# A change to a kernel

A Trainium2 kernel in Tile. Each change is traced through the code before it is run; then its result is given, and at the end why.

## The inputs

From the reference program:

~~~python
D_MODEL = 1024
BATCH = 1
SEQ = 512
DEPTH = 1
FOX_HEADS = 8
FOX_HEAD_DIM = 64
FOX_WIDTH = FOX_HEADS * FOX_HEAD_DIM
FOX_Q_BLOCK = 128
MOBA_HEADS = 8
MOBA_HEAD_DIM = 64
MOBA_WIDTH = MOBA_HEADS * MOBA_HEAD_DIM
MOBA_BLOCK = 256
MOBA_TOPK = 3
MOBA_Q_CHUNK = 16
MLSTM_HEADS = 4
MLSTM_QK_DIM = 64
MLSTM_V_DIM = 128
MLSTM_QK_WIDTH = MLSTM_HEADS * MLSTM_QK_DIM
MLSTM_V_WIDTH = MLSTM_HEADS * MLSTM_V_DIM
MLSTM_CHUNK = 64
MLSTM_CONV = 4
N_BRANCHES = 3
BRANCH_WIDTH = 512
RMS_EPS = 1e-6
NEG = -1e30
SPLIT_SIZES = (
    FOX_WIDTH, FOX_WIDTH, FOX_WIDTH, FOX_WIDTH, FOX_HEADS,
    MOBA_WIDTH, MOBA_WIDTH, MOBA_WIDTH, MOBA_WIDTH,
    2 * MLSTM_QK_WIDTH, MLSTM_V_WIDTH, MLSTM_V_WIDTH, MLSTM_V_WIDTH,
    MLSTM_HEADS, MLSTM_HEADS,
    N_BRANCHES * D_MODEL,
)
IN_WIDTH = int(sum(SPLIT_SIZES))
SPLIT_POINTS = tuple(int(v) for v in np.cumsum(SPLIT_SIZES)[:-1])
kernel_name = "hybrid_fox_moba_mlstm_gated_parallel"
_drawn_inputs = setup_inputs
def setup_inputs(seed: int = 0) -> dict:
    key = jax.random.key(seed)
    ks = jax.random.split(key, 12)
    f32 = jnp.float32
    x = jax.random.normal(ks[0], (BATCH, SEQ, D_MODEL), f32)
    norm_g = 1.0 + 0.02 * jax.random.normal(ks[1], (DEPTH, D_MODEL), f32)
    w_in = jax.random.normal(ks[2], (DEPTH, D_MODEL, IN_WIDTH), f32) * D_MODEL ** -0.5
    fox_b_f = (jnp.linspace(1.0, 4.0, FOX_HEADS, dtype=f32)[None, :]
               + 0.05 * jax.random.normal(ks[3], (DEPTH, FOX_HEADS), f32))
    mlstm_conv_w = jax.random.normal(ks[4], (DEPTH, MLSTM_CONV, 2 * MLSTM_QK_WIDTH), f32) * MLSTM_CONV ** -0.5
    mlstm_b_i = 0.1 * jax.random.normal(ks[5], (DEPTH, MLSTM_HEADS), f32)
    mlstm_b_f = (jnp.linspace(3.0, 6.0, MLSTM_HEADS, dtype=f32)[None, :]
                 + 0.05 * jax.random.normal(ks[6], (DEPTH, MLSTM_HEADS), f32))
    mlstm_head_g = 1.0 + 0.02 * jax.random.normal(ks[7], (DEPTH, MLSTM_V_WIDTH), f32)
    w_branch = jax.random.normal(ks[8], (DEPTH, N_BRANCHES, BRANCH_WIDTH, D_MODEL), f32) * BRANCH_WIDTH ** -0.5
    w_out = jax.random.normal(ks[9], (DEPTH, D_MODEL, D_MODEL), f32) * (0.5 * D_MODEL ** -0.5)
    final_norm_g = 1.0 + 0.02 * jax.random.normal(ks[10], (D_MODEL,), f32)
    return {"x": x, "norm_g": norm_g, "w_in": w_in, "fox_b_f": fox_b_f,
            "mlstm_conv_w": mlstm_conv_w, "mlstm_b_i": mlstm_b_i, "mlstm_b_f": mlstm_b_f,
            "mlstm_head_g": mlstm_head_g, "w_branch": w_branch, "w_out": w_out,
            "final_norm_g": final_norm_g}
def setup_inputs(seed=0):
    import zlib
    import numpy as np
    out = dict(_drawn_inputs(seed))
    spreads = {}
    factors = {'norm_g': 7.118, 'mlstm_b_i': 8.0, 'mlstm_head_g': 8.0, 'final_norm_g': 2.92}
    for name, (base, spread) in spreads.items():
        noise = np.random.default_rng([zlib.crc32(name.encode()), seed]).standard_normal(out[name].shape)
        drawn = base * np.exp(spread * noise) if base else spread * noise
        out[name] = __import__('jax').numpy.asarray(drawn.astype(out[name].dtype))
    for name, factor in factors.items():
        out[name] = (out[name] * factor).astype(out[name].dtype)
    return out
~~~

## The kernel

This version passes the check below.

~~~python
from contextlib import ExitStack
import concourse.bass as bass
import concourse.tile as tile
from concourse import mybir
from concourse.masks import make_identity
from concourse._compat import with_exitstack
F32 = mybir.dt.float32
F32R = mybir.dt.float32r
AF = mybir.ActivationFunctionType
ALU = mybir.AluOpType
PSUM = bass.MemoryType.PSUM
DRAM = bass.MemoryType.DRAM
P = 128
S = 512
D = 1024
NB = S // P
KD = D // P
HD = 64
BW = 512
KB = BW // P
UC = 256
Q = 32
DEEP = 4
EPS = 1e-6
NEG = -1e30
BIG = 3e38
W_RAW = 2
W_SPLIT = 3
AHEAD = 3
FETCH = 5
UNIT = 6 * KD * S
A_Q, A_K, A_V, A_Z, A_F = 0, 512, 1024, 1536, 2048
B_Q, B_K, B_V, B_Z = 2056, 2568, 3080, 3592
C_QK, C_V, C_O, C_Z, C_I, C_F = 4104, 4616, 5128, 5640, 6152, 6156
GATES = 6160
R_CF, R_CI, R_AF = 0, 32, 64
LO = 8
NR = R_AF + 8
@with_exitstack
def hybrid_kernel(ctx: ExitStack, tc: tile.TileContext, x, norm_g, w_in, fox_b_f, mlstm_conv_w,
                  mlstm_b_i, mlstm_b_f, mlstm_head_g, w_branch, w_out, final_norm_g, out):
    nc = tc.nc
    x, out = x[0], out[0]
    w_in_v = w_in[0].rearrange("(k p) c -> p k c", p=P)
    w_out_v = w_out[0].rearrange("(k p) c -> p k c", p=P)
    w_br_v = [w_branch[0, n].rearrange("(k p) c -> p k c", p=P) for n in range(3)]
    const = ctx.enter_context(tc.tile_pool(name="const", bufs=1))
    hn_pool = ctx.enter_context(tc.tile_pool(name="hn", bufs=1))
    wpool = ctx.enter_context(tc.tile_pool(name="w", bufs=1))
    ypool = ctx.enter_context(tc.tile_pool(name="y", bufs=1))
    ev = ctx.enter_context(tc.tile_pool(name="ev", bufs=4))
    small = ctx.enter_context(tc.tile_pool(name="small", bufs=8))
    dram = ctx.enter_context(tc.tile_pool(name="scratch", bufs=1, space=DRAM))
    ps_pj = ctx.enter_context(tc.tile_pool(name="ps_pj", bufs=3, space=PSUM))
    ps_s = ctx.enter_context(tc.tile_pool(name="ps_s", bufs=2, space=PSUM))
    ps_t = ctx.enter_context(tc.tile_pool(name="ps_t", bufs=2, space=PSUM))
    ps_o = ctx.enter_context(tc.tile_pool(name="ps_o", bufs=1, space=PSUM))
    def split(hi, lo, src, scale=1.0):
        nc.scalar.activation(hi, src, AF.Copy, scale=scale)
        if scale == 1.0:
            nc.vector.tensor_tensor(lo, src, hi.bitcast(F32), ALU.subtract)
        else:
            nc.vector.scalar_tensor_tensor(lo, src, scale, hi.bitcast(F32), op0=ALU.mult, op1=ALU.subtract)
    deep = [False]
    class Unit:
        def __init__(self, view, c0, nk=KD, pool=None):
            self.view, self.c0, self.nk, self.pool = view, c0, nk, pool
            self.halves = [None] * (nk // 4)
            self.raws = [None] * (nk // 4)
        def fetch(self, h):
            raw = wpool.tile([P, 4, UC], F32, name="w_raw", bufs=W_RAW)
            (nc.gpsimd if deep[0] else nc.sync).dma_start(raw, self.view[:, 4 * h:4 * h + 4, self.c0:self.c0 + UC])
            self.raws[h] = raw
        def load(self, h, eng=None):
            if self.halves[h] is not None:
                return
            if self.raws[h] is None:
                self.fetch(h)
            pool, bufs = (self.pool or split_pool)[0]
            raw = self.raws[h]
            hi = pool.tile([P, 4, UC], F32R, name="w_hi", bufs=bufs)
            lo = pool.tile([P, 4, UC], F32R, name="w_lo", bufs=bufs)
            nc.scalar.activation(hi, raw, AF.Copy)
            (eng or nc.vector).tensor_tensor(lo, raw, hi.bitcast(F32), ALU.subtract)
            self.halves[h] = hi, lo
    class Piece:
        def __init__(self, j, first, add, chain=None):
            self.j, self.first, self.add, self.chain = j, first, add, chain
            self.halves, self.raws = [None], [None]
        def src(self, r, c):
            k = 4 * r + 2 * self.j
            return w_out_v[:, k:k + 2, c * BW:(c + 1) * BW]
        def fetch(self, h):
            if self.first is None:
                raw = self.chain.raws[0]
            else:
                pool, name, bufs = (wpool, "w_raw", W_RAW) if self.chain is None else self.chain[0]
                raw = pool.tile([P, 4, UC], F32, name=name, bufs=bufs)
                nc.sync.dma_start(wide(raw), self.src(*self.first))
            for q in self.add:
                nc.gpsimd.dma_start(wide(raw), self.src(*q), accum_op=ALU.add)
            self.raws[0] = raw
        load = Unit.load
        pool = None
    def wide(t):
        return t.rearrange("p (k a) c -> p k (a c)", k=2)
    split_pool = [(wpool, W_SPLIT)]
    queue = []
    look = [1, 1]
    def ahead(u, h):
        i = queue.index((u, h))
        for w, hw in queue[i:i + look[0]]:
            w.load(hw)
        for w, hw in queue[i + look[0]:i + look[1]]:
            if w.raws[hw] is None:
                w.fetch(hw)
    def proj_cols(u, act_hi, act_lo, evac):
        banks = [ps_pj.tile([P, S], F32, name="pj") for _ in range(2)]
        for h in range(u.nk // 4):
            ahead(u, h)
            hi, lo = u.halves[h]
            for b in range(2):
                cs = slice(b * P, b * P + P)
                bank = banks[b]
                for kk in range(4):
                    k = 4 * h + kk
                    nc.tensor.matmul(bank, hi[:, kk, cs], act_hi(k), start=k == 0, stop=False)
                    nc.tensor.matmul(bank, hi[:, kk, cs], act_lo(k), start=False, stop=False)
                    nc.tensor.matmul(bank, lo[:, kk, cs], act_hi(k), start=False, stop=k == u.nk - 1)
                    if k == u.nk - 1:
                        evac(b, bank)
                    yield 3 * S
    def proj_rows(u, act_hi, act_lo, evac, per=2):
        for tp in range(NB // per):
            bank = ps_pj.tile([P, per, UC], F32, name="pj")
            for t in range(per):
                tb = per * tp + t
                reg = bank[:, t]
                ts_ = slice(tb * P, tb * P + P)
                for h in range(2):
                    ahead(u, h)
                    hi, lo = u.halves[h]
                    for kk in range(4):
                        k = 4 * h + kk
                        nc.tensor.matmul(reg, act_hi(k)[:, ts_], hi[:, kk], start=k == 0, stop=False)
                        nc.tensor.matmul(reg, act_hi(k)[:, ts_], lo[:, kk], start=False, stop=False)
                        nc.tensor.matmul(reg, act_lo(k)[:, ts_], hi[:, kk], start=False, stop=k == KD - 1)
                        if k == KD - 1 and t == per - 1:
                            evac(tp, bank)
                        yield 3 * UC
    def run(*mains):
        for m in mains:
            for _ in m:
                pass
    def weave(mains, total, side, part=1.0):
        done, at = 0, 0
        for m in mains:
            for cost in m:
                at += cost
                while done < len(side) and at * len(side) >= part * total * (done + 1):
                    side[done]()
                    done += 1
        for f in side[done:]:
            f()
    ident = const.tile([P, P], F32, name="ident")
    make_identity(nc, ident)
    eps_t = const.tile([P, 1], F32, name="eps_t")
    nc.gpsimd.memset(eps_t, EPS)
    mhalf = const.tile([P, 1], F32, name="mhalf")
    nc.gpsimd.memset(mhalf, -0.5)
    ones_r = const.tile([P, P], F32R, name="ones_r")
    nc.vector.tensor_scalar(ones_r, ident, 0.0, 1.0, op0=ALU.mult, op1=ALU.add)
    h_hi = hn_pool.tile([P, KD, S], F32R, name="h_hi")
    h_lo = hn_pool.tile([P, KD, S], F32R, name="h_lo")
    hh = lambda k: h_hi[:, k]
    hl = lambda k: h_lo[:, k]
    a_col = const.tile([P, NB, 4], F32, name="a_col")
    NGV = KB + 4 * KB
    gv = const.tile([P, NGV], F32, name="gv")
    gv4 = const.tile([P, KB], F32, name="gv4")
    scr = dram.tile([16, S], F32, name="scr")
    scr_r = dram.tile([4, S], F32, name="scr_r")
    merged = hn_pool.tile([P, KD, S], F32, name="merged")
    phase = ExitStack()
    att = phase.enter_context(tc.tile_pool(name="att", bufs=1))
    def new_bias():
        return att.tile([P, S], F32, name="bias", bufs=4)
    b_f = const.tile([NR, 1], F32, name="b_f")
    nc.vector.memset(b_f, 0.0)
    w_f = ev.tile([P, S], F32, name="ev")[:, 0:KD * 16].rearrange("p (k c) -> p k c", c=16)
    ctx.enter_context(tc.manual_schedule(engines={mybir.EngineType.PE}))
    def gate_rows():
        w_fs = att.tile([P, KD, NR + LO], F32R, name="ptl1", bufs=2)
        nc.vector.tensor_scalar(w_fs, h_hi[:, :, S - NR - LO:S].bitcast(F32), 0.0, None, op0=ALU.mult)
        for c, r, n in ((4, R_CF, 4), (0, R_CI, 4), (8, R_AF, 8)):
            split(w_fs[:, :, r:r + n], w_fs[:, :, r + LO:r + LO + n], w_f[:, :, c:c + n])
        fps = ps_pj.tile([P, S], F32, name="pj")
        for k in range(KD):
            nc.tensor.matmul(fps[0:NR + LO], w_fs[:, k], hh(k), start=k == 0, stop=False)
            nc.tensor.matmul(fps[0:NR + LO], w_fs[:, k], hl(k), start=False, stop=k == KD - 1)
        pre, shifted, lg, ones_s = (new_bias() for _ in range(4))
        cum = ev.tile([P, S], F32, name="ev")
        nc.scalar.activation(pre[0:NR + LO], fps[0:NR + LO], AF.Copy)
        nc.sync.dma_start(shifted[0:NR], pre[LO:LO + NR])
        nc.vector.scalar_tensor_tensor(pre[0:NR], pre[0:NR], b_f, shifted[0:NR], op0=ALU.add, op1=ALU.add)
        nc.scalar.activation(lg[0:NR], pre[0:NR], AF.Abs)
        nc.scalar.activation(lg[0:NR], lg[0:NR], AF.Exp, scale=-1.0)
        nc.scalar.activation(lg[0:NR], lg[0:NR], AF.Ln, bias=1.0)
        nc.vector.scalar_tensor_tensor(lg[0:NR], pre[0:NR], 0.0, lg[0:NR], op0=ALU.min, op1=ALU.subtract)
        nc.gpsimd.memset(ones_s, 1.0)
        nc.vector.tensor_tensor_scan(cum[0:NR], ones_s[0:NR], lg[0:NR], 0.0, op0=ALU.mult, op1=ALU.add)
        af = slice(R_AF, R_AF + 8)
        nc.scalar.activation(lg[af], cum[af], AF.Copy, scale=-1.0)
        nc.sync.dma_start(scr[0:8], lg[af])
        a_row, nm, em = shifted[0:4], ones_s[0:4], lg[0:4]
        nc.scalar.activation(a_row, pre[R_CI:R_CI + 4], AF.Copy)
        nc.vector.tensor_tensor(a_row, a_row, cum[0:4], ALU.subtract)
        nc.vector.tensor_tensor_scan(nm, a_row, a_row, 0.0, op0=ALU.max, op1=ALU.max)
        nc.vector.tensor_scalar(nm, nm, -1.0, None, op0=ALU.mult)
        nc.sync.dma_start(scr[8:12], nm)
        nc.vector.tensor_tensor(em, nm, cum[0:4], ALU.subtract)
        nc.scalar.activation(em, em, AF.Exp)
        nc.sync.dma_start(scr[12:16], em)
        def columns():
            aps = ps_o.tile([P, S], F32, name="po")
            for b in range(NB):
                nc.tensor.transpose(aps[:, 4 * b:4 * b + 4], a_row[:, b * P:(b + 1) * P], ident[0:4, 0:4])
            nc.vector.tensor_copy(a_col, aps[:, 0:4 * NB].rearrange("p (b h) -> p b h", h=4))
        return columns
    def rows(e):
        return slice(HD * e, HD * e + HD), slice(HD - HD * e, P - HD * e)
    def make_q(src, scale, name):
        res = []
        for e in range(2):
            r, o = rows(e)
            t = stk.tile([P, S], F32R, name=name)
            nc.scalar.activation(t[r], src[r], AF.Copy, scale=scale)
            nc.vector.scalar_tensor_tensor(t[o], src[r], scale, t[r].bitcast(F32),
                                           op0=ALU.mult, op1=ALU.subtract)
            res.append(t)
        return res
    def make_k(src, scale, name):
        res = []
        for e in range(2):
            r, o = rows(e)
            th = stk.tile([P, S], F32R, name=name + "h")
            tl = stk.tile([P, S], F32R, name=name + "l")
            nc.scalar.activation(th[r], src[r], AF.Copy, scale=scale)
            nc.vector.scalar_tensor_tensor(tl[r], src[r], scale, th[r].bitcast(F32),
                                           op0=ALU.mult, op1=ALU.subtract)
            nc.gpsimd.dma_start(th[o].bitcast(F32), th[r].bitcast(F32))
            nc.gpsimd.dma_start(tl[o].bitcast(F32), tl[r].bitcast(F32))
            res.append((th, tl))
        return res
    def silu2(bank, tag="zs"):
        z = att.tile([P, S], F32, name=tag, bufs=4)
        t = ev.tile([P, S], F32, name="ev")
        nc.scalar.activation(t, bank, AF.Tanh, scale=0.5)
        nc.vector.scalar_tensor_tensor(z, t, 1.0, bank, op0=ALU.add, op1=ALU.mult)
        return z
    def new_y():
        return (ypool.tile([P, S], F32R, name="y_hi", bufs=6),
                ypool.tile([P, S], F32R, name="y_lo", bufs=6))
    class Group:
        def __init__(self, g, cq, ck, cv, cz, bias, ys):
            self.g, self.bias, self.ys = g, bias, ys
            self.q, self.k, self.z = [], [], []
            self.u = {n: Unit(w_in_v, c + g * UC) for n, c in (("q", cq), ("k", ck), ("v", cv), ("z", cz))}
        def units(self, order):
            return [self.u[n] for n in order]
        def mains(self, order):
            return [getattr(self, "proj_" + n)() for n in order]
        def proj_q(self):
            def evac(b, bank):
                self.q += make_q(bank, HD ** -0.5, "sq_")
            yield from proj_cols(self.u["q"], hh, hl, evac)
        def proj_k(self):
            def evac(b, bank):
                self.k += make_k(bank, 1.0, "sk_")
            yield from proj_cols(self.u["k"], hh, hl, evac)
        def proj_z(self):
            yield from proj_cols(self.u["z"], hh, hl, lambda b, bank: self.z.append(silu2(bank)))
        def proj_v(self):
            self.v = att.tile([P, NB, 2, 2 * P], F32R, name="v", bufs=2)
            def evac(tp, bank):
                src = bank.rearrange("p t (r a b) -> p (t r) a b", r=2, b=HD)
                v = self.v[:, 2 * tp:2 * tp + 2].rearrange("p t r c -> p (t r) c")
                hi = v.rearrange("p r (a b) -> p r a b", b=HD)[:, :, 0:4:3, :]
                lo = v[:, :, HD:3 * HD].rearrange("p r (a b) -> p r a b", b=HD)
                nc.scalar.activation(hi, src, AF.Copy)
                nc.vector.tensor_tensor(lo, src, hi.bitcast(F32), ALU.subtract)
            yield from proj_rows(self.u["v"], hh, hl, evac)
        def scores(self, n):
            h, half = divmod(n, 2)
            if half == 0:
                self.bt = self.bias(4 * self.g + h)
            whole, diag = self.bt
            kh, kl = self.k[h]
            self.pr[n] = []
            for i in (2 * half, 2 * half + 1):
                w = (i + 1) * P
                sp = ps_s.tile([P, S], F32, name="sp")
                qs = self.q[h][:, i * P:(i + 1) * P]
                nc.tensor.matmul(sp[:, :w], qs, kh[:, :w], start=True, stop=False)
                nc.tensor.matmul(sp[:, :w], qs, kl[:, :w], start=False, stop=True)
                if half:
                    pr = att.tile([P, S], F32, name="pr", bufs=2)
                else:
                    if i == 0:
                        pr0 = att.tile([P, 2, 2 * P], F32, name="pr0")
                    pr = pr0[:, i]
                nmax = small.tile([P, 1], F32, name="nmax")
                if diag is None:
                    nc.vector.tensor_tensor_reduce(pr[:, :w], sp[:, :w], whole[:, S - w:S], -1.0, BIG,
                                                   ALU.add, ALU.min, nmax)
                else:
                    dmax = small.tile([P, 1], F32, name="dmax") if i else nmax
                    ds_ = slice(w - P, w)
                    nc.vector.tensor_tensor_reduce(pr[:, ds_], sp[:, ds_], diag[:, ds_], -1.0, BIG,
                                                   ALU.add, ALU.min, dmax)
                    if i:
                        nc.vector.tensor_tensor_reduce(pr[:, :w - P], sp[:, :w - P], whole[:, :w - P], -1.0,
                                                       dmax, ALU.add, ALU.min, nmax)
                den = small.tile([P, 1], F32, name="den")
                nc.scalar.activation(pr[:, :w], pr[:, :w], AF.Exp, bias=nmax, scale=-1.0, accum_out=den)
                rden = small.tile([P, 1], F32, name="rden")
                nc.vector.reciprocal(rden, den)
                nc.scalar.activation(pr[:, :w], pr[:, :w], AF.Copy, scale=rden)
                self.pr[n].append(pr)
        def transposes(self, n):
            half = n % 2
            c = (4 * half + 3) * Q
            pth = att.tile([P, 4, c], F32R, name=f"pth{half}", bufs=1)
            ptl = att.tile([P, 4, c], F32R, name=f"ptl{half}", bufs=2)
            tr = att.tile([P, 4, c], F32, name=f"tr{half}")
            at = 0
            for pr in self.pr.pop(n):
                nj = 2 * half + 1 + (at > 0)
                nc.vector.transpose(tr[:, :, at:at + nj * Q].rearrange("p b (j k) -> p b j k", k=Q),
                                    pr[:, :nj * P].rearrange("p (j b k) -> p b j k", b=4, k=Q))
                at += nj * Q
            raw = ptl.bitcast(F32)
            turned = dram.tile([4, Q, 4, c], F32, name=f"turned{half}", bufs=2)
            nc.sync.dma_start(turned.rearrange("a k b c -> (a k) b c"), tr)
            for b in range(4):
                nc.sync.dma_start(raw[b * Q:(b + 1) * Q], turned[:, :, b].rearrange("a k c -> k a c"))
            nc.scalar.activation(pth, raw, AF.Copy)
            nc.vector.tensor_tensor(ptl, raw, pth.bitcast(F32), ALU.subtract)
            self.pt[n] = pth, ptl
        def values(self, n):
            h, half = divmod(n, 2)
            p, e = divmod(h, 2)
            pth, ptl = self.pt.pop(n)
            if half == 0:
                self.po = ps_o.tile([P, S], F32, name="po")
            po = self.po
            last = 2 * half + 1
            n0 = last * Q
            for j in range(last + 1):
                o0 = P if j == last else 0
                reg = po[:, half * 2 * P + o0:(half + 1) * 2 * P]
                vj = self.v[:, j, p, e * P:e * P + P]
                for t in (pth, ptl):
                    if j == last:
                        src = t[:, :, n0 + j * Q:n0 + (j + 1) * Q]
                    else:
                        src = bass.AP(t.tensor, t.offset + j * Q, [t.ap[0], [n0, 2], t.ap[1], [1, Q]])
                    nc.tensor.matmul(reg, vj, src, start=j == 0 and t is pth, stop=j == last and t is ptl)
            if half == 1:
                r, o = rows(e)
                if e == 0:
                    self.comb = ev.tile([P, S], F32, name="ev")
                comb = self.comb
                nc.scalar.activation(comb[r], po[o], AF.Copy)
                nc.vector.tensor_tensor(comb[r], po[r], comb[r], ALU.add)
                if e == 1:
                    nc.vector.scalar_tensor_tensor(comb, comb, 0.5, self.z[p], op0=ALU.mult, op1=ALU.mult)
                    y = new_y()
                    split(y[0], y[1], comb)
                    self.ys.append(y)
        def side(self):
            self.pr, self.pt = {}, {}
            steps = []
            for n in range(8 + DEEP):
                if n < 8:
                    steps.append(lambda n=n: self.scores(n))
                if 0 < n < 9:
                    steps.append(lambda n=n: self.transposes(n - 1))
                if n >= DEEP:
                    steps.append(lambda n=n: self.values(n - DEEP))
            return steps
    def row_bcast(row):
        t = new_bias()
        nc.gpsimd.dma_start(t, scr[row:row + 1, :].partition_broadcast(P))
        return t
    def add_mask(t, sign):
        d = new_bias()
        nc.gpsimd.affine_select(out=d.rearrange("p (a b) -> p a b", b=P), in_=t.rearrange("p (a b) -> p a b", b=P),
                                pattern=[[0, NB], [-sign, P]], compare_op=ALU.is_ge, fill=NEG, base=0,
                                channel_multiplier=sign)
        return d
    def fox_bias(h):
        whole = row_bcast(h)
        return whole, add_mask(whole, 1)
    def moba_bias(h):
        t = new_bias()
        nc.gpsimd.iota(t, pattern=[[1, S]], base=P - S, channel_multiplier=-1,
                       allow_small_or_imprecise_dtypes=True)
        nc.gpsimd.affine_select(out=t, in_=t, pattern=[[-1, S]], compare_op=ALU.is_ge,
                                fill=NEG, base=S - P, channel_multiplier=1)
        nc.vector.tensor_scalar(t, t, 2.0 ** -(h + 1), None, op0=ALU.mult)
        return t, None
    class Merge:
        def __init__(self, n, ys, emit):
            self.ys, self.emit = ys, emit
            self.g = [Unit(w_in_v, GATES + n * D + u * UC) for u in range(D // UC)]
            self.b = [Unit(w_br_v[n], u * UC, KB) for u in range(D // UC)]
        def units(self):
            return [u for pair in zip(self.g, self.b) for u in pair]
        def main(self):
            for u in range(D // UC):
                ts_ = []
                def gate(b, bank):
                    t = ev.tile([P, S], F32, name="ev")
                    nc.scalar.activation(t, bank, AF.Tanh, scale=0.5)
                    ts_.append(t)
                yield from proj_cols(self.g[u], hh, hl, gate)
                yield from proj_cols(self.b[u], lambda k: self.ys[k][0], lambda k: self.ys[k][1],
                                     lambda b, bank: self.emit(2 * u + b, ts_[b], bank))
    def emit_first(d, t, b):
        nc.vector.scalar_tensor_tensor(merged[:, d], t, 1.0, b, op0=ALU.add, op1=ALU.mult)
    def emit_add(d, t, b):
        nc.vector.scalar_tensor_tensor(t, t, 1.0, b, op0=ALU.add, op1=ALU.mult)
        nc.vector.tensor_tensor(merged[:, d], merged[:, d], t, ALU.add)
    def fold(t, out):
        u, v = slice(0, HD), slice(HD, P)
        nc.vector.tensor_tensor(t[u], t[u], t[v], ALU.add)
        nc.scalar.activation(out[u], t[u], AF.Copy)
        nc.vector.tensor_tensor(out[v], t[u], out[u].bitcast(F32), ALU.subtract)
        return out
    class Mlstm:
        def __init__(self, ys):
            self.ys = ys
            self.q, self.k, self.v, self.o, self.z = [], [], [], [], []
            self.u = {n + str(i): Unit(w_in_v, c + i * UC) for i in range(2)
                      for n, c in (("x", C_QK), ("v", C_V), ("o", C_O), ("z", C_Z))}
        def units(self, order):
            return [self.u[n] for n in order]
        def mains(self, order):
            return [getattr(self, "proj_" + n[0])(int(n[1])) for n in order]
        def proj_x(self, i):
            def evac(b, bank):
                blk = 2 * i + b
                wv = lambda j: gv[:, KB + j * KB + blk:KB + j * KB + blk + 1]
                acc = ev.tile([P, S], F32, name="ev")
                nc.scalar.activation(acc, bank, AF.Copy, scale=wv(3))
                for j in (2, 1, 0):
                    sh = 3 - j
                    nc.vector.scalar_tensor_tensor(acc[:, sh:], bank[:, :S - sh], wv(j), acc[:, sh:],
                                                   op0=ALU.mult, op1=ALU.add)
                t = ev.tile([P, S], F32, name="ev")
                nc.scalar.activation(t, acc, AF.Tanh, scale=0.5)
                nc.vector.scalar_tensor_tensor(acc, t, 1.0, acc, op0=ALU.add, op1=ALU.mult)
                if i == 0:
                    self.q += make_k(acc, 0.5, "sk_")
                else:
                    self.k += make_q(acc, 0.5 * HD ** -0.5, "sq_")
            yield from proj_cols(self.u[f"x{i}"], hh, hl, evac)
        def proj_v(self, i):
            v = att.tile([P, NB, 2, 2 * P], F32R, name="v", bufs=2)
            self.v.append(v)
            def evac(tp, bank):
                vt = v[:, 2 * tp:2 * tp + 2].rearrange("p t r c -> p (t r) c")
                split(vt[:, :, 0:P], vt[:, :, P:2 * P], bank.rearrange("p t (r c) -> p (t r) c", r=2))
            yield from proj_rows(self.u[f"v{i}"], hh, hl, evac)
        def proj_o(self, i):
            def evac(b, bank):
                t = att.tile([P, S], F32, name="so", bufs=4)
                nc.scalar.activation(t, bank, AF.Tanh, scale=0.5)
                self.o.append(t)
            yield from proj_cols(self.u[f"o{i}"], hh, hl, evac)
        def proj_z(self, i):
            yield from proj_cols(self.u[f"z{i}"], hh, hl, lambda b, bank: self.z.append(silu2(bank)))
        def weights(self, m):
            h, j = divmod(m, NB)
            if j == 0:
                self.nmb = row_bcast(8 + h)
                self.nmd = add_mask(self.nmb, -1)
            nmb, nmd = self.nmb, self.nmd
            qh, ql = self.q[h]
            t0 = j * P
            n = S - t0
            ks = self.k[h][:, t0:t0 + P]
            sp = ps_s.tile([P, S], F32, name="sp")
            nc.tensor.matmul(sp[:, :n], ks, qh[:, t0:], start=True, stop=False)
            nc.tensor.matmul(sp[:, :n], ks, ql[:, t0:], start=False, stop=True)
            w = att.tile([P, S], F32, name="pr", bufs=2)
            bias = a_col[:, j, h:h + 1]
            nc.scalar.activation(w[:, 0:P], nmd[:, t0:t0 + P], AF.Exp, bias=bias)
            if n > P:
                nc.scalar.activation(w[:, P:n], nmb[:, t0 + P:], AF.Exp, bias=bias)
            nc.vector.tensor_tensor(w[:, :n], sp[:, :n], w[:, :n], ALU.mult)
            wh = att.tile([P, S], F32R, name=("pth1", "wh")[m % 2], bufs=(1, 1)[m % 2])
            wl = att.tile([P, S], F32R, name="ptl1", bufs=2)
            split(wh[:, :n], wl[:, :n], w[:, :n])
            self.w[m] = wh, wl
            if j == 0:
                self.sum = ev.tile([P, S], F32, name="ev")
                nc.gpsimd.tensor_copy(self.sum, w)
            else:
                nc.vector.tensor_tensor(self.sum[:, t0:], self.sum[:, t0:], w[:, :n], ALU.add)
            if j == NB - 1:
                self.sums[h] = fold(self.sum, att.tile([P, S], F32R, name="tr1"))
        def values(self, m):
            h, j = divmod(m, NB)
            t0 = j * P
            n = S - t0
            wh, wl = self.w.pop(m)
            if j == 0:
                self.num = ps_o.tile([P, S], F32, name="po")
            num = self.num
            v = self.v[h // 2]
            vh, vl = v[:, j, h % 2, 0:P], v[:, j, h % 2, P:2 * P]
            nc.tensor.matmul(num[:, t0:], vh, wh[:, :n], start=j == 0, stop=False)
            nc.tensor.matmul(num[:, t0:], vh, wl[:, :n], start=False, stop=False)
            nc.tensor.matmul(num[:, t0:], vl, wh[:, :n], start=False, stop=j == NB - 1)
            if j == NB - 1:
                den = ps_t.tile([P, S], F32, name="pt")
                nc.tensor.matmul(den, ones_r, self.sums.pop(h), start=True, stop=True)
                nc.scalar.activation(self.dall[32 * h:32 * h + 32], den[32 * h:32 * h + 32], AF.Abs)
                u = self.o[h]
                nc.vector.scalar_tensor_tensor(u, u, 1.0, num, op0=ALU.add, op1=ALU.mult)
                sq = ev.tile([P, S], F32, name="ev")
                nc.scalar.activation(sq, u, AF.Square, scale=0.5)
                self.sq = fold(sq, att.tile([P, S], F32R, name="pr0"))
        def squares(self, h):
            ms = ps_t.tile([P, S], F32, name="pt")
            nc.tensor.matmul(ms, ones_r, self.sq, start=True, stop=True)
            hr = slice(32 * h, 32 * h + 32)
            nc.scalar.activation(self.msall[hr], ms[hr], AF.Copy, scale=1.0 / P)
        def finish(self):
            dall = self.dall
            em_all = new_bias()
            for h in range(4):
                nc.sync.dma_start(em_all[32 * h:32 * h + 32], scr[12 + h:13 + h].partition_broadcast(32))
            nc.vector.tensor_tensor(dall, dall, em_all, ALU.max)
            nc.vector.scalar_tensor_tensor(dall, dall, EPS, dall, op0=ALU.mult, op1=ALU.mult)
            nc.vector.tensor_tensor(dall, dall, self.msall, ALU.add)
            nc.scalar.activation(dall, dall, AF.Sqrt)
            nc.vector.reciprocal(dall, dall)
            for h in range(4):
                nc.sync.dma_start(scr_r[h:h + 1], dall[32 * h:32 * h + 1])
            for h in range(4):
                u = self.o[h]
                r = new_bias()
                nc.sync.dma_start(r, scr_r[h:h + 1].partition_broadcast(P))
                nc.vector.scalar_tensor_tensor(u, u, gv4[:, h:h + 1], self.z[h], op0=ALU.mult, op1=ALU.mult)
                nc.vector.tensor_tensor(u, u, r, ALU.mult)
                y = new_y()
                split(y[0], y[1], u)
                self.ys.append(y)
        def side(self):
            self.w, self.sums = {}, {}
            def start():
                self.dall, self.msall = new_bias(), new_bias()
                self.weights(0)
            steps = [start]
            for m in range(4 * NB):
                h, j = divmod(m, NB)
                if m + 1 < 4 * NB:
                    steps.append(lambda m=m: self.weights(m + 1))
                steps.append(lambda m=m: self.values(m))
                if j == 1 and h:
                    steps.append(lambda h=h: self.squares(h - 1))
            steps += [lambda: None] * 2
            steps.append(lambda: self.squares(3))
            steps.append(self.finish)
            return steps
    ys_a, ys_b, ys_c = [], [], []
    fox = [Group(g, A_Q, A_K, A_V, A_Z, fox_bias, ys_a) for g in range(2)]
    moba = [Group(g, B_Q, B_K, B_V, B_Z, moba_bias, ys_b) for g in range(2)]
    mlstm = Mlstm(ys_c)
    merge_a = Merge(0, ys_a, emit_first)
    merge_c = Merge(2, ys_c, emit_add)
    m_order = ("o0", "o1", "v0", "z0", "x0", "x1", "v1", "z1")
    room = [[], [], [], []]
    own = [Piece(j, (0, 0), [(1, 0)], room[j]) for j in range(2)]
    lone = [Piece(j, (1, 1), [], room[2 + j]) for j in range(2)]
    two = [Piece(j, None, [(1, 1)], own[j]) for j in range(2)]
    pieces = ([own[0], lone[0], own[1], lone[1]] + two
              + [Piece(j, None, [(1, 0)], lone[j]) for j in range(2)]
              + [Piece(j, None, [(0, 1)], two[j]) for j in range(2)]
              + [Piece(j, (0, 0), []) for j in range(2)] + [Piece(j, (0, 1), []) for j in range(2)])
    def emit_last(d, t, b):
        emit_add(d, t, b)
        if d % 2:
            combine(d // 2)
        if d in (2, 4):
            for w in pieces[d - 2:d]:
                w.fetch(0)
    merge_b = Merge(1, ys_b, emit_last)
    order = (fox[0].units("vqkz") + fox[1].units("vzqk") + mlstm.units(m_order) + merge_a.units()
              + moba[0].units("vqkz") + moba[1].units("vzqk") + merge_c.units())
    order += merge_b.units()
    queue_out = [(w, 0) for w in pieces]
    queue += [(u, h) for u in order for h in range(u.nk // 4)] + queue_out
    def prologue():
        with tc.tile_pool(name="init", bufs=1) as init:
            first, second = fox[0].u["v"], fox[0].u["q"]
            warm = init.tile([P, 1], F32, name="warm")
            idle = init.tile([P, S], F32R, name="idle")
            nc.vector.memset(idle.bitcast(F32), 0.0)
            spin = ps_s.tile([P, S], F32, name="sp")
            def keep_busy(n):
                for _ in range(n):
                    nc.tensor.matmul(spin, idle[:, 0:P], idle, start=True, stop=True)
            xs = [init.tile([P, D], F32, name=f"x{t}") for t in range(NB)]
            g8, sel = init.tile([KD, P], F32, name="g8"), init.tile([P, KD, P], F32R, name="sel")
            g8s = init.tile([P, P], F32R, name="g8s")
            one, two = slice(0, KD), slice(32, 32 + KD)
            g8v = norm_g[0].rearrange("(k p) -> k p", p=P)
            for t in range(NB):
                nc.sync.dma_start(xs[t], x[t * P:(t + 1) * P])
                if t < 2:
                    first.fetch(t)
            g_in = [ps_o.tile([P, BW], F32, name="po"), ps_pj.tile([P, BW], F32, name="pj")]
            by_hand = ExitStack()
            by_hand.enter_context(tc.manual_schedule(engines={
                mybir.EngineType.Activation, mybir.EngineType.DVE, mybir.EngineType.Pool}))
            nc.scalar.dma_start(g8, g8v)
            nc.vector.memset(g8s.bitcast(F32), 0.0)
            nc.vector.tensor_tensor(sel, ident[:, 0:KD, None].to_broadcast([P, KD, P]),
                                    ident[:, 32:32 + KD, None].to_broadcast([P, KD, P]), ALU.add)
            nc.scalar.activation(warm, eps_t, AF.Square)
            nc.scalar.activation(g8s[one], g8, AF.Copy)
            nc.vector.tensor_tensor(g8s[two], g8, g8s[one].bitcast(F32), ALU.subtract)
            def spread(c):
                for kk in range(4):
                    k = 4 * c + kk
                    reg = g_in[c][:, kk * P:(kk + 1) * P]
                    nc.tensor.matmul(reg, sel[:, k], g8s, start=True, stop=True)
            keep_busy(7)
            spread(0)
            keep_busy(0)
            spread(1)
            keep_busy(1)
            for h in range(2):
                second.fetch(h)
            gr = merged[0:NGV, KD - 1, 0:P]
            nc.sync.dma_start(w_f[:, :, 0:8], w_in_v[:, :, C_I:C_I + 8])
            nc.sync.dma_start(w_f[:, :, 8:16], w_in_v[:, :, A_F:A_F + 8])
            nc.sync.dma_start(b_f[R_CF:R_CF + 4], mlstm_b_f.rearrange("o h -> h o"))
            nc.sync.dma_start(b_f[R_CI:R_CI + 4], mlstm_b_i.rearrange("o h -> h o"))
            nc.sync.dma_start(b_f[R_AF:R_AF + 8], fox_b_f.rearrange("o h -> h o"))
            nc.sync.dma_start(gr[0:KB], mlstm_head_g[0].rearrange("(k p) -> k p", p=P))
            nc.sync.dma_start(gr[KB:NGV], mlstm_conv_w[0].rearrange("j (k p) -> (j k) p", p=P))
            ss = init.tile([P, NB], F32, name="ss")
            rstd = init.tile([P, NB], F32, name="rstd")
            def square(t):
                sq = merged[:, 0:2].rearrange("p a b -> p (a b)")
                nc.scalar.activation(sq, xs[t], AF.Square, accum_out=ss[:, t:t + 1])
            def stat(t):
                st, rt = ss[:, t:t + 1], rstd[:, t:t + 1]
                nc.vector.tensor_scalar(st, st, 1.0 / D, EPS, op0=ALU.mult, op1=ALU.add)
                nc.gpsimd.tensor_tensor(rt, st, mhalf, ALU.pow)
            def normalise(t):
                rt = rstd[:, t:t + 1]
                for c in range(2):
                    hs = slice(c * BW, (c + 1) * BW)
                    nc.vector.scalar_tensor_tensor(xs[t][:, hs], xs[t][:, hs], rt, g_in[c],
                                                   op0=ALU.mult, op1=ALU.mult)
            def transpose(t):
                cs = slice(t * P, (t + 1) * P)
                for kp, (pool, name) in enumerate(((ps_t, "pt"), (ps_s, "sp"))):
                    tp = pool.tile([P, S], F32, name=name)
                    for kk in range(4):
                        k = 4 * kp + kk
                        nc.tensor.transpose(tp[:, kk * P:(kk + 1) * P], xs[t][:, k * P:(k + 1) * P], ident)
                    ks_ = slice(4 * kp, 4 * kp + 4)
                    split(h_hi[:, ks_, cs], h_lo[:, ks_, cs], tp.rearrange("p (k q) -> p k q", q=P))
            proj = fox[0].proj_v()
            def halves_of(n):
                for _ in range(n * KD // 2):
                    next(proj)
            square(0)
            stat(0)
            normalise(0)
            first.load(0)
            square(1)
            stat(1)
            transpose(0)
            normalise(1)
            halves_of(1)
            first.load(1)
            square(2)
            stat(2)
            transpose(1)
            halves_of(1)
            normalise(2)
            square(3)
            stat(3)
            halves_of(1)
            normalise(3)
            transpose(2)
            halves_of(1)
            transpose(3)
            second.load(0)
            halves_of(2)
            second.load(1)
            look[:] = AHEAD, FETCH
            by_hand.close()
            gps = ps_o.tile([P, S], F32, name="po")
            nc.tensor.transpose(gps[:, 0:NGV], gr, ident[0:NGV, 0:NGV])
            nc.vector.tensor_copy(gv, gps[:, 0:NGV])
            nc.vector.tensor_scalar(gv4, gv[:, 0:KB], 0.25, None, op0=ALU.mult)
            run(proj)
    prologue()
    stk = phase.enter_context(tc.tile_pool(name="stk", bufs=4))
    deep[0] = True
    a_columns = gate_rows()
    run(*fox[0].mains("qkz"))
    a_columns()
    weave(fox[1].mains("vzqk"), 4 * UNIT, fox[0].side(), 0.85)
    weave(mlstm.mains(m_order), 8 * UNIT, fox[1].side(), 0.6)
    deep[0] = False
    weave([merge_a.main()] + moba[0].mains("vqkz"), 10 * UNIT, mlstm.side(), 0.75)
    deep[0] = True
    weave(moba[1].mains("vzqk"), 4 * UNIT, moba[0].side(), 0.85)
    weave([merge_c.main()], 6 * UNIT, moba[1].side())
    phase.close()
    deep[0] = False
    fin = ctx.enter_context(tc.tile_pool(name="fin", bufs=1))
    m = [(fin.tile([P, 4, 2 * P], F32R, name=f"m_hi{n}"), fin.tile([P, 4, 2 * P], F32R, name=f"m_lo{n}"))
         for n in range(7)]
    for j, r in enumerate(room):
        r.append((fin, f"sum{j}", 1))
    def combine(u, late=1):
        j = u % 2
        lo, hi = slice(0, 2 * P), slice(2 * P, S)
        d0, d1 = merged[:, 2 * j:2 * j + 2], merged[:, 4 + 2 * j:6 + 2 * j]
        if u < 2:
            parts = ((0, d0[:, :, hi], d0[:, :, lo], 0.5), (5, d0[:, :, hi], None, -0.5))
        else:
            parts = ((1, d1[:, :, lo], None, 0.5), (2, d1[:, :, hi], d1[:, :, lo], 0.5),
                     (3, d0[:, :, hi], d1[:, :, lo], 0.5), (4, d0[:, :, hi], d1[:, :, hi], 0.5),
                     (6, d0[:, :, lo], d1[:, :, lo], 0.5))
        for n, a, b, scale in parts[2:] if late == 2 else parts[:2] if u == 3 else parts:
            src = a
            if b is not None:
                src = ev.tile([P, S], F32, name="ev").rearrange("p (k q) -> p k q", k=2)
                nc.vector.tensor_tensor(src, a, b, ALU.subtract)
            split(m[n][0][:, 2 * j:2 * j + 2], m[n][1][:, 2 * j:2 * j + 2], src, scale)
    xr = fin.tile([P, NB, D], F32, name="xr")
    nc.sync.dma_start(xr, x.rearrange("(t p) d -> p t d", p=P))
    g_bc = [new_y()[0].bitcast(F32) for _ in range(2)]
    for c in range(2):
        nc.sync.dma_start(g_bc[c], final_norm_g[c * BW:(c + 1) * BW].partition_broadcast(P))
    run(merge_b.main())
    fss = fin.tile([P, NB, 2], F32, name="fss")
    frs = fin.tile([P, NB], F32, name="frs")
    def partial(n, w, j, t, bank, start):
        hi, lo = [wide(h) for h in w.halves[0]]
        for kk in range(2):
            k = 2 * j + kk
            ah, al = (a[:, k, t * P:(t + 1) * P] for a in m[n])
            more = dict(skip_group_check=not start)
            nc.tensor.matmul(bank, ah, hi[:, kk], start=start and k == 0, stop=False, **more)
            nc.tensor.matmul(bank, ah, lo[:, kk], start=False, stop=False, **more)
            nc.tensor.matmul(bank, al, hi[:, kk], start=False, stop=k == 3, **more)
    def product(n, at, banks, start, then):
        for j in range(2):
            ahead(pieces[at + j], 0)
            for t in range(2):
                partial(n, pieces[at + j], j, t, banks[t], start)
                if j == 1:
                    then(t)
    def total(bank, half, t, c, op):
        xt = xr[:, 2 * half + t, c * BW:(c + 1) * BW]
        nc.vector.tensor_tensor(xt, xt, bank, op)
    def square(tb, c):
        sq = ev.tile([P, S], F32, name="ev")
        nc.scalar.activation(sq, xr[:, tb, c * BW:(c + 1) * BW], AF.Square, scale=D ** -0.5,
                             accum_out=fss[:, tb, c:c + 1])
    def gain(tb, c):
        xt = xr[:, tb, c * BW:(c + 1) * BW]
        yt = ev.tile([P, S], F32, name="ev") if c and tb < 2 else xt
        nc.vector.tensor_tensor(yt, xt, g_bc[c], ALU.mult)
        y_out[c, tb] = yt
    def finished(tb, c):
        square(tb, c)
        gain(tb, c)
    y_out = {}
    def stat(tb):
        s1 = frs[:, tb:tb + 1]
        nc.vector.scalar_tensor_tensor(s1, fss[:, tb, 0:1], fss[:, tb, 1:2], eps_t, op0=ALU.add, op1=ALU.add)
        nc.gpsimd.tensor_tensor(s1, s1, mhalf, ALU.pow)
    def store(tb):
        s1 = frs[:, tb:tb + 1]
        rows_ = slice(tb * P, tb * P + P)
        for c, eng in ((0, nc.sync), (1, nc.scalar if tb == 1 else nc.sync)):
            yt = y_out[c, tb]
            if c == 1 or tb > 1:
                nc.scalar.activation(yt, yt, AF.Copy, scale=s1)
            else:
                nc.vector.tensor_scalar(yt, yt, s1, None, op0=ALU.mult)
            eng.dma_start(out[rows_, c * BW:(c + 1) * BW], yt)
    xb, zb, yb = ([pool.tile([P, BW], F32, name=name) for _ in range(2)]
                  for pool, name in ((ps_s, "sp"), (ps_t, "pt"), (ps_pj, "pj")))
    for j in range(2):
        for n, at, banks in ((1, 2 * j, xb), (2, 2 * j + 1, zb)):
            ahead(pieces[at], 0)
            for t in range(2):
                partial(n, pieces[at], j, t, banks[t], True)
                if j == 1:
                    total(banks[t], n - 1, t, n - 1, ALU.add)
    combine(3, 2)
    product(3, 4, xb, False, lambda t: total(xb[t], 1, t, 0, ALU.add))
    def first_half(t):
        total(zb[t], 1, t, 0, ALU.subtract)
        finished(2 + t, 0)
    product(4, 6, zb, False, first_half)
    def second_half(t):
        total(xb[t], 1, t, 1, ALU.subtract)
        finished(2 + t, 1)
        stat(2 + t)
        store(2 + t)
    product(5, 8, xb, False, second_half)
    def third_half(t):
        total(yb[t], 0, t, 0, ALU.add)
        finished(t, 0)
    product(6, 10, yb, True, third_half)
    for j in range(2):
        ahead(pieces[12 + j], 0)
    with tc.manual_schedule(engines={mybir.EngineType.Activation, mybir.EngineType.DVE, mybir.EngineType.Pool}):
        for t in range(2):
            for j in range(2):
                partial(0, pieces[12 + j], j, t, xb[t], False)
            total(xb[t], 0, t, 1, ALU.subtract)
            square(t, 1)
            if t:
                store(0)
            gain(t, 1)
            stat(t)
        store(1)
_INS = ['x', 'norm_g', 'w_in', 'fox_b_f', 'mlstm_conv_w', 'mlstm_b_i', 'mlstm_b_f', 'mlstm_head_g',
        'w_branch', 'w_out', 'final_norm_g']
_OUTS = [((1, 512, 1024), 'float32')]
def kernel(**inputs):
    import numpy as _np
    import concourse.bacc as _bacc
    import concourse.tile as _tile
    from concourse import mybir as _mybir
    from concourse.bass_utils import run_bass_kernel_spmd as _run
    nc = _bacc.Bacc("TRN2", target_bir_lowering=False, num_devices=1)
    arrays, args = {}, []
    for name in _INS:
        a = _np.ascontiguousarray(inputs[name])
        arrays[f"in_{name}_dram"] = a
        args.append(nc.dram_tensor(f"in_{name}_dram", a.shape, _mybir.dt.from_np(a.dtype), kind="ExternalInput").ap())
    for i, (shape, dtype) in enumerate(_OUTS):
        dt = _mybir.dt.from_np(_np.dtype(dtype))
        args.append(nc.dram_tensor(f"out_{i}_dram", shape, dt, kind="ExternalOutput").ap())
    with _tile.TileContext(nc) as tc:
        hybrid_kernel(tc, *args)
    r = _run(nc, [arrays], core_ids=[0])
    return r.results[0]["out_0_dram"]
~~~

## The check

Each version is built for the chip and then run in the instruction-level simulator with its race detector on. The run must end, and the outputs must be finite and agree with the reference within bounds. A version can fail by a data race, a semaphore race, a deadlock, NaN or inf, wrong values, a read of memory that it has not written, or a refusal by the build. The simulator fills memory that was never written with NaN and refuses most reads of bytes that still belong to an earlier tile. Tile gives a tile its slot at its first write; tiles of one tag take their slots in the order in which the code first writes them, while other ready work may be reordered; a deadlock over slots is found when the kernel is built.

## Change 1, to the kernel above

~~~diff
--- before.py
+++ after.py
@@ -65,13 +65,14 @@
     class Unit:
         def __init__(self, view, c0, nk=KD, pool=None):
             self.view, self.c0, self.nk, self.pool = view, c0, nk, pool
+            self.aside = False
             self.halves = [None] * (nk // 4)
             self.raws = [None] * (nk // 4)
         def fetch(self, h):
             raw = wpool.tile([P, 4, UC], F32, name="w_raw", bufs=W_RAW)
             (nc.gpsimd if deep[0] else nc.sync).dma_start(raw, self.view[:, 4 * h:4 * h + 4, self.c0:self.c0 + UC])
             self.raws[h] = raw
-        def load(self, h, eng=None):
+        def load(self, h):
             if self.halves[h] is not None:
                 return
             if self.raws[h] is None:
@@ -81,7 +82,8 @@
             hi = pool.tile([P, 4, UC], F32R, name="w_hi", bufs=bufs)
             lo = pool.tile([P, 4, UC], F32R, name="w_lo", bufs=bufs)
             nc.scalar.activation(hi, raw, AF.Copy)
-            (eng or nc.vector).tensor_tensor(lo, raw, hi.bitcast(F32), ALU.subtract)
+            eng = nc.gpsimd if self.aside and h else nc.vector
+            eng.tensor_tensor(lo, raw, hi.bitcast(F32), ALU.subtract)
             self.halves[h] = hi, lo
     class Piece:
         def __init__(self, j, first, add, chain=None):
@@ -101,7 +103,7 @@
                 nc.gpsimd.dma_start(wide(raw), self.src(*q), accum_op=ALU.add)
             self.raws[0] = raw
         load = Unit.load
-        pool = None
+        pool, aside = None, False
     def wide(t):
         return t.rearrange("p (k a) c -> p k (a c)", k=2)
     split_pool = [(wpool, W_SPLIT)]
@@ -564,7 +566,7 @@
             def start():
                 self.dall, self.msall = new_bias(), new_bias()
                 self.weights(0)
-            steps = [start]
+            steps = [lambda: None] * 4 + [start]
             for m in range(4 * NB):
                 h, j = divmod(m, NB)
                 if m + 1 < 4 * NB:
@@ -579,10 +581,13 @@
     ys_a, ys_b, ys_c = [], [], []
     fox = [Group(g, A_Q, A_K, A_V, A_Z, fox_bias, ys_a) for g in range(2)]
     moba = [Group(g, B_Q, B_K, B_V, B_Z, moba_bias, ys_b) for g in range(2)]
+    for g in (fox[1], moba[1]):
+        for u in g.units("zqk"):
+            u.aside = True
     mlstm = Mlstm(ys_c)
     merge_a = Merge(0, ys_a, emit_first)
     merge_c = Merge(2, ys_c, emit_add)
-    m_order = ("o0", "o1", "v0", "z0", "x0", "x1", "v1", "z1")
+    m_order = ("o0", "o1", "v0", "z0", "v1", "z1", "x0", "x1")
     room = [[], [], [], []]
     own = [Piece(j, (0, 0), [(1, 0)], room[j]) for j in range(2)]
     lone = [Piece(j, (1, 1), [], room[2 + j]) for j in range(2)]
@@ -720,12 +725,12 @@
     a_columns = gate_rows()
     run(*fox[0].mains("qkz"))
     a_columns()
-    weave(fox[1].mains("vzqk"), 4 * UNIT, fox[0].side(), 0.85)
-    weave(mlstm.mains(m_order), 8 * UNIT, fox[1].side(), 0.6)
+    weave(fox[1].mains("vzqk"), 4 * UNIT, fox[0].side(), 1.0)
+    weave(mlstm.mains(m_order), 8 * UNIT, fox[1].side(), 0.72)
     deep[0] = False
     weave([merge_a.main()] + moba[0].mains("vqkz"), 10 * UNIT, mlstm.side(), 0.75)
     deep[0] = True
-    weave(moba[1].mains("vzqk"), 4 * UNIT, moba[0].side(), 0.85)
+    weave(moba[1].mains("vzqk"), 4 * UNIT, moba[0].side(), 1.0)
     weave([merge_c.main()], 6 * UNIT, moba[1].side())
     phase.close()
     deep[0] = False
~~~

### Trace

1. The diff, in order.
- `Unit.__init__` gains `self.aside = False`, and `load` loses its `eng` argument.
- `load` picks `nc.gpsimd` for the `w_lo` subtraction when `self.aside and h`. It touches tags `w_raw`, `w_hi`, `w_lo`.
- `Piece` gains the class attribute `aside = False`.
- `Mlstm.side` gets four empty steps in front of `start`.
- `u.aside = True` is set for the z, q, k units of `fox[1]` and `moba[1]`.
- `m_order` moves `v1`, `z1` ahead of `x0`, `x1`. It touches tags `v`, `zs`, `pj`, `sk_h`, `sk_l`, `sq_` and the queue.
- The weave parts become 1.0, 0.72 and 1.0 for the sides of `fox[0]`, `fox[1]` and `moba[0]`.

2. The `load` hunk. Does any caller still pass `eng`? The printed calls are `w.load(hw)`, `first.load(0)`, `first.load(1)`, `second.load(0)` and `second.load(1)`; none does. `Piece` borrows `load = Unit.load` and finds `aside` as a class attribute. The operands `lo`, `raw` and `hi.bitcast(F32)` are all SBUF tiles, so the Trainium skill's rule that GPSIMD cannot access PSUM is met. The subtraction is elementwise on each partition, so no Q7 core reads another core's partitions within it. `hi` comes from ScalarE and `raw` from a DMA; Tile orders both by dependencies. This closes.

3. The aside loop. `units("zqk")` reads `self.u[n]`, filled in `Group.__init__`, and the loop runs before `queue` is built. Its loop variables `g` and `u` are not read later as free names: the functions that use `u` or `g` bind their own. This closes.

4. First weave, part 1.0. UNIT is 6·8·512 = 24576, and each 256-column projection with `nk` = 8 costs exactly one UNIT (written U). A `Group` side has 8 scores, 8 transposes and 8 values, 24 steps. Step k is issued at k·4U/24 = 0.167k U. The order is S0; S1 T0; S2 T1; S3 T2; S4 T3 V0; S5 T4 V1; S6 T5 V2; S7 T6 V3; T7 V4; V5; V6; V7. Tag `sq_` has 4 slots, all held by `fox[0].q`. `fox[1]` q occupies 2U to 3U, with evacuations at 2.75U and 3.0U. The first pair needs S0..S3 (step 6, 1.0U). The second pair needs S4..S7; S7 is step 17, 2.83U, before 3.0U. The k evacuations at 3.75U and 4.0U come later still. V7 is step 24 at 4.0U. The `fox[1]` v tile takes the second slot of `v`, so nothing there waits on `fox[0]`. No cycle here. The third changed weave, for moba, has the same step arithmetic.

5. Second weave, part 0.72 over 8U, together with the new `m_order`. Step k of `fox[1].side()` is issued at 0.72·8U·k/24 = 0.24k U. T7 is step 20 (4.80U), V4 step 21 (5.04U), V5 step 22 (5.28U), V6 step 23 (5.52U), V7 step 24 (5.76U). Projections are o0 0–1U, o1 1–2U, v0 2–3U, z0 3–4U, v1 4–5U, z1 5–6U, x0 6–7U, x1 7–8U.

6. Slots of tag `v`. The tiles are `att.tile([P, NB, 2, 2 * P], F32R, name="v", bufs=2)`, in the order `fox[0].v`, `fox[1].v`, mlstm v0, mlstm v1. v0 is first written at its first evacuation, 2.5U, when `fox[0]` values are all issued, so it takes that slot. v1 is first written by `split(vt[:, :, 0:P], ...)` in the evacuation of tp = 0, at 4.5U. Which slot can it take? v0 is read by `Mlstm.values` for h = 0 and 1, issued only in the next weave. The other slot is `fox[1].v`, read by `vj = self.v[:, j, p, e * P:e * P + P]` through V7 at 5.76U. So v1's evacuation waits for V7.

7. Does that wait merely delay ScalarE, or does PE depend on it before V7? PE keeps program order by `tc.manual_schedule(engines={mybir.EngineType.PE})`. The projection banks are `ps_pj` with `bufs=3`. v1 tp = 0 fills bank A (4.0–4.5U) and tp = 1 fills bank B (4.5–5.0U). Both are read only by evacuations into v1, so both stay held. z1 calls `proj_cols`: for h = 0, b = 0 its first matmul at 5.0U takes the third slot C, free once z0's evacuations are done. For h = 0, b = 1 the first matmul comes after four `yield 3 * S`, 4·1536 = 6144 = 0.25U, so at 5.25U. It needs a fourth `pj` slot.

8. Could A, B or C be free at that matmul? C holds z1 b = 0, whose evacuation follows h = 1 at 5.75U. A and B wait on v1's slot. V4 (5.04U) is already issued, but V5 (5.28U), V6 and V7 stand after the 5.25U matmul in PE's fixed order, and each reads `fox[1].v`. The cycle is: z1 b = 1 matmul waits for bank A's release; that waits for v1's evacuation; that waits for the release of `fox[1].v`; that waits for V7's matmul; that is behind the z1 matmul on PE. Reordering on ScalarE or VectorE cannot break it, since no link depends on their order.

9. Check against the version before. There v1 was seventh, 6–7U, with first evacuation at 6.5U, and with part 0.6 V7 came at 4.8U. The slot was already released, so the count agrees with a passing build. With 0.72 and the old order V7 at 5.76U would still precede 6.5U; the order hunk together with the part makes the cycle.

10. Other tags in this weave. `zs` has 4 slots: z0 takes the two of `fox[0]`. z1 b = 0 needs `fox[1].z[0]`, released by V3 (step 19, 4.56U), against 5.75U; b = 1 needs V7 at 5.76U against 6.0U. Both would be met. `sk_h` and `sk_l` for x0 need `fox[1]` scores done, S7 at 4.08U against 6.75U. Both close.

11. `Mlstm.side` grows from 39 to 43 steps over 0.75·10U = 7.5U. moba[0] v has its first evacuation at 6.5U and needs mlstm `values(7)`, near step 22, about 3.84U. moba[0] q has its first evacuation at 7.75U, after the side ends at 7.5U. No further cycle.

12. Weighing. The new GPSIMD subtraction, the empty steps and the first weave close. The wait of mlstm v1 for the `fox[1].v` slot, with only three `pj` banks and PE in program order, is a closed cycle on every schedule. It concerns slots, so it should be met while the kernel is being built, before any value is computed. The forecast is a deadlock.

Verdict before the run: it deadlocks (chance of passing: 3 in 100).

### Result

The version deadlocked.

~~~text
DeadlockException: Deadlock detected!
Tile v_2019 (needed by I-2120, InstActivation from kernel.py::59) is waiting for a slot of tag 'v' (without tag= or offset=, a tile's tag is its name) of pool 'att' (bufs=2); all of that tag's slots are held by v_1719, v_668.
Tile pr_2635 (needed by I-2636, InstActivation from kernel.py::501) is waiting for a slot of tag 'pr' (without tag= or offset=, a tile's tag is its name) of pool 'att' (bufs=2); all of that tag's slots are held by pr_2568, pr_2600.
Tile pj_2202 (needed by I-2226, InstMatmult from kernel.py::129) is waiting for a slot of tag 'pj' (without tag= or offset=, a tile's tag is its name) of pool 'ps_pj' (bufs=3); all of that tag's slots are held by pj_2020, pj_2122, pj_2201.
Tile pth1_2168 (needed by I-2179, InstActivation from kernel.py::349) is waiting for a slot of tag 'pth1' (without tag= or offset=, a tile's tag is its name) of pool 'att' (bufs=1); all of that tag's slots are held by pth1_1975.
Tile w_raw_2253 (needed by I-2254, InstDMACopy from kernel.py::73) is waiting for a slot of tag 'w_raw' (without tag= or offset=, a tile's tag is its name) of pool 'w' (bufs=2); all of that tag's slots are held by w_raw_2069, w_raw_2207.
Tile w_hi_2249 (needed by I-2251, InstActivation from kernel.py::84) is waiting for a slot of tag 'w_hi' (without tag= or offset=, a tile's tag is its name) of pool 'w' (bufs=3); all of that tag's slots are held by w_hi_2021, w_hi_2065, w_hi_2203.
If the tiles on a line above must be live at the same time, raise bufs= for their tag or give some of them another tag.
  line 868, in kernel: with _tile.TileContext(nc) as tc:
~~~

## Trying a fix

Steps 6 to 8 found it: `v_2019` is mlstm v1, waiting while `v_1719` and `v_668` hold both slots of tag `v`; `pj_2202` is z1's second bank, the fourth of tag `pj`. A repair must put V7 before that matmul; lowering the part keeps the new `m_order`.

~~~diff
--- before.py
+++ after.py
@@ -727,5 +727,5 @@
     a_columns()
     weave(fox[1].mains("vzqk"), 4 * UNIT, fox[0].side(), 1.0)
-    weave(mlstm.mains(m_order), 8 * UNIT, fox[1].side(), 0.72)
+    weave(mlstm.mains(m_order), 8 * UNIT, fox[1].side(), 0.64)
     deep[0] = False
     weave([merge_a.main()] + moba[0].mains("vqkz"), 10 * UNIT, mlstm.side(), 0.75)
~~~

With 0.64 the 24 steps end at 5.12 UNIT, so V7 precedes z1's second bank at 5.25 UNIT. The `v` slot frees, v1's evacuation runs and its bank returns. The margin is only 0.13 UNIT, but program order on PE is exact. V3 at 4.05 UNIT still serves `zs`, and S7 at 3.63 serves `sk_` and `sq_`. The remaining risk is a fault hidden in the later weaves or in the GPSIMD subtraction; the counts there close. Chance of passing: 88 in 100.

The patched version passed the check.

The run confirms that 0.64 with the new `m_order` builds and passes; the patched version was not run on a chip. The patch cures the fault for the check and gives up only the later spread of `fox[1]`'s side, 0.72. "A repair must put V7 before that matmul" is too strong as a rule about slots: by slot count a third `v` slot would also break the cycle, if SBUF had room for its 8192 bytes a partition beside the other pools (not run). No hunk was tested alone.

## Why change 1 failed

The deciding rule is the check's slot rule joined to the code's fixed PE order: a tile takes its slot at its first write, which must wait for the last reader of the tile that held it. If that reader is a matmul behind one that needs a PSUM bank held by the waiting evacuation, neither can go. Before the change, v1's first evacuation at 6.5U came after V7 at 4.8U.

On a chip. The build stops while the instructions are being ordered, so no program exists and nothing reaches a chip.

The trace in hindsight. Steps 5 to 8 decided it, and the message bears them out. Step 9 rightly found that order and part act together: the patched version keeps the new order and passes with V7 at 5.12U. The case of 0.72 with the old order was not run. The patched version also keeps the GPSIMD subtraction, the `aside` flags, the 1.0 parts and the four empty steps, so the findings of steps 2 to 4 and step 11 hold in it for the check.

To carry over. When a change reorders woven projections or stretches the side work beside them, compare the first write of each new tile of a shared tag with the last reader of the tile whose slot it takes. If the write comes first, count whether PE, held to code order, can reach that reader before its PSUM banks run out.
